# A change to a kernel

A Trainium2 kernel in raw Bass. Each change is traced through the code before it is run; then its result is given, and at the end why.

## The inputs

From the reference program:

~~~python
D_MODEL = 1024
BATCH = 1
SEQ = 512
DEPTH = 2
PLE_DIM = 256
HEAD_DIM = 64
SB_WIDTH = D_MODEL // 4
SB_HEADS = SB_WIDTH // HEAD_DIM
MLA_WIDTH = D_MODEL // 2
MLA_HEADS = MLA_WIDTH // HEAD_DIM
MLA_NOPE_DIM = 64
MLA_ROPE_DIM = 32
MLA_V_DIM = HEAD_DIM
MLA_Q_RANK = 384
MLA_KV_RANK = 256
CONV_WIDTH = D_MODEL // 4
CONV_K = 3
MIX_WIDTH = SB_WIDTH + MLA_WIDTH + CONV_WIDTH
IN_SIZES = (SB_WIDTH, SB_WIDTH, SB_WIDTH,
            MLA_Q_RANK, MLA_KV_RANK, MLA_ROPE_DIM,
            CONV_WIDTH, CONV_WIDTH, CONV_WIDTH)
IN_WIDTH = sum(IN_SIZES)
D_FF = 2816
Q_BLOCK = 128
ROPE_BASE = 10000.0
EPS = 1e-6
NEG_INF = -1e30
N_HEADS_A = 12
N_KV_A = 4
IDX_HEADS = 8
IDX_DIM = 64
IDX_ROPE_DIM = 32
TOPK_MAX = 256
DIL_PATTERNS = ((128, 1), (512, 4), (2048, 16))
HEADS_PER_DIL = 4
N_MEM_HEADS = 4
MEM_TOKENS = 256
D_FF_2 = ((8 * D_MODEL // 3 + 255) // 256) * 256
BLK = 128
ROPE_THETA = 10000.0
NEG = -1e30
A_IN = sum(A_SIZES)
B_IN = sum(B_SIZES)
def setup_inputs(seed=0):
    out = dict(first_inputs(seed))
    for name, value in second_inputs(seed + 1).items():
        if name != "x":
            out[name + "_2"] = value
    return out
def setup_inputs(seed=0):
    import zlib
    import numpy as np
    out = dict(_drawn_inputs(seed))
    spreads = {}
    factors = {'g_mla_q': 6.565,
     'g_mla_kv': 4.512,
     'g_ple_pre': 3.488,
     'l0_norm_mix_2': 7.922,
     'l0_norm_mem_2': 8.0,
     'l0_norm_ffn_2': 7.766,
     'l1_norm_mix_2': 8.0,
     'l1_norm_mem_2': 22.373,
     'l1_norm_ffn_2': 21.551}
    for name, (base, spread) in spreads.items():
        noise = np.random.default_rng([zlib.crc32(name.encode()), seed]).standard_normal(out[name].shape)
        drawn = base * np.exp(spread * noise) if base else spread * noise
        out[name] = __import__('jax').numpy.asarray(drawn.astype(out[name].dtype))
    for name, factor in factors.items():
        out[name] = (out[name] * factor).astype(out[name].dtype)
    return out
~~~

## The kernel

This version passes the check below. Parts that the changes do not touch are left out, as marked.

~~~python
from contextlib import ExitStack, contextmanager
from dataclasses import dataclass
import numpy as np
import concourse.bass as bass
from concourse import mybir
P = 128
D, S, DEPTH = 1024, 512, 2
KD = D // P
QB = S // P
PLE = 256
HD = 64
FF = 2816
# ... lines 13 to 35 left out
UP_PIECES, DOWN_PIECES = 2 * PLAIN, EARLY_PIECES + 3 * (KD - EARLY_M)
# ... lines 37 to 43 left out
V_POST1, V_POST2, V_PRE_MIX, V_POST_MIX, V_PRE2, V_PRE_PLE, V_POST_PLE, V_NEXT = range(0, 64, 8)
# ... lines 45 to 76 left out
    def full(self, s, k=1):
        self.items[s.name] = self.items.get(s.name, 0) + k
        return self._value(s) + self.credit.get(s.name, 0)
# ... lines 80 to 98 left out
def program(nc, A, trips):
# ... lines 100 to 106 left out
    def sb(name, shape, dt=F32, offset=None):
        n = int(np.prod(shape[1:])) * (2 if dt == BF16 else 4)
        o = region(-(-n // 32) * 32) if offset is None else offset
        return nc.alloc_sbuf_tensor_at(name, list(shape), dt, offset=o)
    KB = 1024
    X = sb("X", [P, KD, S])
    HHo, HLo = region(16 * KB), region(16 * KB)
    HH = sb("HH", [P, KD, S], F32R, offset=HHo)
# ... lines 115 to 118 left out
    RY = sb("RY", [P, S], offset=RYo)
# ... lines 120 to 133 left out
    VL = sb("VL", [P, NV])
# ... lines 135 to 153 left out
    DS = RY
# ... lines 155 to 175 left out
    OH = {"dsa": sb("OHa", [P, KD, S], F32R, offset=ar + 56 * KB), "dil": sb("OHb", [P, KD // 2, S], F32R, offset=ar + 56 * KB), "mla": HH}
# ... lines 177 to 196 left out
    PA, PB, PC, PD = (ctx.enter_context(nc.psum_tensor(f"ps{x}", [P, 2, S], F32)) for x in "ABCD")
    MS_Y, MS_X = PD[:, 0], PD[:, 1]
# ... lines 199 to 217 left out
    dve_step = sem("dve_step")
    act_step = sem("act_step")
    x_ready, x_held = sem("x_ready"), sem("x_held")
    hh_ready, hl_ready = sem("hh_ready"), sem("hl_ready")
# ... lines 222 to 251 left out
    pos_in, tab_saved = sem("pos_in"), sem("tab_saved")
    tab_arg, tab_ok = sem("tab_arg"), sem("tab_ok")
# ... lines 254 to 258 left out
    v_col = lambda c: VL[:, c:c + 1]
# ... lines 260 to 313 left out
    MASKED = MS_X[:, 0:P]
# ... lines 315 to 328 left out
    def heads_out(t, bank, which, group):
        end, size, c, b = out_groups(which)[group]
        if b is None:
# ... lines 332 to 401 left out
    gate_square = lambda m: YSS[:] if m == 0 else SQ[:, 1] if m == KD - 1 else MS_X
# ... lines 403 to 412 left out
    def _(sp):
# ... lines 414 to 434 left out
        def ffn(normed=True):
# ... lines 436 to 449 left out
            plain = n.now(piece_used) - UP_PIECES
            a, c, b, a2 = (raw[slots[i]][:] for i in (0, 1, 3, 4))
            v = n.room(pair_index)
            sp.wait_ge(piece_used, plain + used[0])
            part(a, v, 0, a_in)
            sp.wait_ge(piece_used, plain + used[1])
            part(c, v, 1, c_in)
            sp.wait_ge(piece_used, plain + used[2])
            part(DX, v, 2, d_in)
            part(a2, v, 0, a2_in)
            sp.wait_ge(piece_used, plain + used[3])
# ... lines 461 to 503 left out
    def _(pool):
# ... lines 505 to 528 left out
        def add_to(slot, v, j, s):
            pool.dma_start(raw[slot][:], A["ws"][bass.ds((v - 1) * 4 + j, 1)].rearrange("a p n -> p (a n)"), accum_op=ALU.add).then_inc(s, 16)
        def sums(slots, first):
# ... lines 532 to 534 left out
            pool.tensor_tensor(raw[slots[1]][:], raw[slots[1]][:], DX, ALU.add).then_inc(sum_ready, 1)
# ... lines 536 to 539 left out
            pool.tensor_tensor(raw[slots[2]][:], raw[slots[1]][:], raw[slots[0]][:], ALU.add).then_inc(sum_ready, 1)
# ... lines 541 to 545 left out
            pool.tensor_tensor(raw[slots[5]][:], raw[slots[2]][:], raw[slots[3]][:], ALU.add).then_inc(sum_ready, 1)
# ... lines 547 to 602 left out
    def _(pe):
# ... lines 604 to 610 left out
        def piece(slot, out, hi, lo, tiles, start=True, stop=True, cols=(0, P), first_tile=0, done=piece_used):
# ... lines 612 to 616 left out
            if done is not None:
                mm.then_inc(done, 1)
        def chunk_high(slot, out, k):
            w = slice(k * P, (k + 1) * P)
            pe.matmul(out, WH[slot][:, w], HH[:, k], start=k == 0, stop=False)
            pe.matmul(out, WL[slot][:, w], HH[:, k], start=False, stop=False)
# ... lines 623 to 630 left out
        def first_four(outs, fill=0):
# ... lines 632 to 640 left out
            for k in range(KD):
                pe.wait_ge(hh_ready, n.full(hh_ready))
# ... lines 643 to 650 left out
        def first_two_by_chunk(outs):
            two = [(next_slot(), out) for out in outs]
            pe.wait_ge(w_split, n.full(w_split, 2))
            for k in range(KD):
                pe.wait_ge(hh_ready, n.full(hh_ready))
# ... lines 656 to 660 left out
        def whole(out, slot=None):
            slot = next_slot() if slot is None else slot
            pe.wait_ge(w_split, n.full(w_split))
            piece(slot, out, HH, HL, KD)
        def whole_around_mean_square(out, slot):
            pe.wait_ge(w_split, n.full(w_split))
            piece(slot, out, HH, HL, KD // 2, stop=False, done=None)
            mean_square_x()
            piece(slot, out, HH[:, KD // 2:], HL[:, KD // 2:], KD // 2, start=False, first_tile=KD // 2)
        def mean_square_x():
            pe.wait_ge(cf_in, 16)
            pe.wait_ge(xsum_ready, n.full(xsum_ready))
            pe.matmul(MS_X, onen, Y[:, 0], start=True, stop=True).then_inc(xms_ready, 1)
        def first_by_piece(outs):
            for i, out in enumerate(outs):
                slot = next_slot()
                pe.wait_ge(w_split, n.full(w_split))
                for k in range(KD):
                    if i == 0:
                        pe.wait_ge(hh_ready, n.full(hh_ready))
# ... lines 681 to 696 left out
        def pair(p, slots, first=False):
# ... lines 698 to 703 left out
            product(0, slots, b0, True, HH[:, near, t0], HL[:, near, t0])
# ... lines 705 to 709 left out
            product(3, slots, b0, False, HH[:, far, t0], HL[:, far, t0])
# ... lines 711 to 713 left out
            product(5, slots, b3, False, HH[:, far, t1], HL[:, far, t1])
# ... lines 715 to 776 left out
        def embed_and_gates():
# ... lines 778 to 801 left out
            for k in range(KD):
                pe.wait_ge(hh_ready, n.full(hh_ready))
# ... lines 804 to 834 left out
        def squares(k, width=S, out=MS_X, some=None):
# ... lines 836 to 839 left out
        def project_mix():
# ... lines 841 to 844 left out
            for p in range(6, IN_A):
# ... lines 846 to 849 left out
                if p == 8:
                    squares(KKV, out=MS_X)
# ... lines 852 to 980 left out
        def dil_exchange():
            pe.wait_ge(xm_ready, n.full(xm_ready))
            for layout, at in ((0, E_TO_STEP), (1, E_TO_BLOCK)):
                mm = pe.matmul(MS_X[:, layout * P:(layout + 1) * P], exch[:, at:at + P], XM[:, layout].rearrange("p r n -> p (r n)"),
# ... lines 985 to 1015 left out
        def attend(which, last_sums=None):
# ... lines 1017 to 1022 left out
            def scores(j):
# ... lines 1024 to 1034 left out
                for s in range(last + 1):
                    for x, (h, q, segs, values, cols) in enumerate(pairs[j]):
                        qa, key, mask, at_mask, at_key, w = (q, *segs[s]) if q is not None else segs[s]
                        mm = pe.matmul(score_bank(which, 2 * j + x)[:, at_key:at_key + w], qa, key, start=s == 0,
                                       stop=s == last and mask is None, skip_group_check=True)
                for x, (h, q, segs, values, cols) in enumerate(pairs[j]):
                    for seg in segs:
                        mask, at_mask = seg[-4], seg[-3]
                        if mask is not None:
# ... lines 1044 to 1073 left out
            for j in range(len(pairs) + late + weighed_late):
# ... lines 1075 to 1078 left out
                if last_sums is not None and j == 1:
# ... lines 1080 to 1109 left out
        def memory_squares(step):
            squares(KD, MEM, out=MS_Y, some=(2 * step, 2 * step + 1))
        def next_piece(p, between=()):
# ... lines 1113 to 1115 left out
            for stop, then in (*between, (KD, None)):
                if stop > at:
                    piece(slot, PA[:, p % 2], HH[:, at:], HL[:, at:], stop - at, at == 0, stop == KD, first_tile=at,
                          done=piece_used if stop == KD else None)
                at = stop
                if then is not None:
# ... lines 1122 to 1185 left out
                    rotate(ropes[4 * g + 2 * (c - 4):4 * g + 2 * (c - 4) + 2])
                if 4 <= p < 8:
                    memory_squares(p - 4)
        def memory_heads():
            pe.wait_ge(ch_ready, n.full(ch_ready, KD))
            pe.wait_ge(cl_ready, n.full(cl_ready, KD))
            for c in range(4):
                pe.wait_ge(pj_done, n.room(pj_done))
                pe.wait_ge(w_split, n.full(w_split))
                piece(next_slot(), PA[:, c % 2, 0:MEM], NH, NL, KD)
        for layer in range(DEPTH):
            ffn(first=layer == 0)
            mean_square_y()
            n.full(x_ready, KD)
            project_mix()
            last_sums = stick_breaking_and_latent_heads()
            n.full(ol_ready, 4)
            attend("mla", last_sums)
            out_projection("mla")
            ffn()
            n.full(x_ready, 2 * KD)
            embed_and_gates()
            keep_clock(PA[:, 0], BORDER_FILL)
            mean_square_y()
            n.full(x_ready, KD)
        for kind in ("dsa", "dil"):
            if kind == "dsa":
                project_dsa()
                memory_heads()
                to_tokens("mem_dsa")
                to_tokens("dsa")
                attend("dsa")
            else:
                project_dil()
                memory_heads()
                dil_scores()
                attend("mem_dil")
                dil_weigh()
            if kind == "dsa":
                out_projection("dsa", False)
            else:
                pe.wait_ge(pt_done, n.now(pt_done))
                for m in range(KD):
                    output_room(False)
                    if m % 2 == 0:
                        pe.wait_ge(w_split, n.full(w_split))
                        held = next_slot()
                    heads_piece("dil", held, PC[:, m % 2], 4 * (m % 2), piece_used if m % 2 else part_done)
            ffn(False)
        mean_square_x()
    @block.scalar
    def _(act):
        n = Counts(act, credit, trips)
        def load(dst, src, s):
            act.dma_start(dst, src).then_inc(s, 16)
        act.sem_inc(out_free, 2)
        act.sem_inc(vt_done, 2)
        load(VALL[:], A["vec"], vec_in)
        for k in range(0, KD, 2):
            load(X[:, k:k + 2], A["x"][:, k:k + 2], x_in[k // 2])
        load(cf[:], A["cf"], cf_in)
        load(MRAW[:], A["mask"], consts_in)
        def tables_for(what):
            act.nop(nofuse=True)
            if what == LOG_EXP:
                act.preload_act_table_set(what)
            else:
                act.preload_act_table(what)
        def rstd(src, out, size, ready, extra=0.0, w=S):
            act.activation(out[:, 0:w], src[:, 0:w], ACT.Ln, scale=-1.0 / size, bias=epsc[:, 0:1]).then_inc(act_step, 1)
            act.wait_ge(act_step, n.full(act_step))
            act.activation(out[:, 0:w], out[:, 0:w], ACT.Exp, scale=-0.5, bias=0.0 if not extra else lnsc[:, 0:1]).then_inc(ready, 1)
        def embed(m):
            done = piece_used if m % 4 == 3 else part_done
            act.wait_ge(done, n.full(done))
            act.activation(PROJ[:, m], em_bank(m), ACT.Copy).then_inc(em_done, 1)
        def full(k, gain):
            act.activation(BF[:, k], X[:, k], ACT.Copy, scale=gain(k)).then_inc(bf_ready, 1)
        def pre_norm(gain, embedding=False, plain=False, before_ffn=False, down_high=None):
            for k in range(KD):
# ... lines 1266 to 1272 stand in the diff
                act.activation(x_square(k) if plain else Y[:, k], X[:, k], ACT.Square).then_inc(xs_ready, 1)
                if before_ffn:
                    full(k, gain)
                if embedding and k + 2 < KD:
                    embed(k + 2)
            if plain:
                n.full(qs_taken)
            act.wait_ge(xms_ready, n.full(xms_ready))
            rstd(MS_X, RS, D, rs_ready)
        def input_norm(gain):
            for k in range(KD):
                if k % 2 == 0:
                    act.wait_ge(x_in[k // 2], 16)
                if k >= 4:
                    act.wait_ge(hl_ready, k - 3)
                act.activation(x_bank(k), X[:, k], ACT.Copy).then_inc(x_held, 1)
                act.activation(HH[:, k], X[:, k], ACT.Copy, scale=gain(k)).then_inc(hh_ready, 1)
            for k in range(KD):
                act.activation(Y[:, k], X[:, k], ACT.Square).then_inc(xs_ready, 1)
            for k in range(KD):
                full(k, gain)
            act.wait_ge(xms_ready, n.full(xms_ready))
            rstd(MS_X, RS, D, rs_ready)
        def residual(gain, embedding=False, before_ffn=False):
            act.wait_ge(ms_ready, n.full(ms_ready))
            rstd(MS_Y, MS_Y, D, ry_ready)
            if embedding:
                act.wait_ge(tab_saved, n.full(tab_saved, 32))
                embed(0)
                embed(1)
            pre_norm(gain, embedding=embedding, before_ffn=before_ffn)
        def squares(chunks, bank, size, out, extra=0.0, w=S):
            for k, c in enumerate(chunks):
                act.wait_ge(sq_used, n.room(sq_used))
                act.activation(SQ[:, k % 2, 0:w], c, ACT.Square).then_inc(sq_ready, 1)
            act.wait_ge(sq_used, n.now(sq_used))
            rstd(bank, out, size, rc_ready, extra, w)
        def ffn(normed=True, layer=None):
            tables_for(ACT.Silu)
            slots = part_slots(normed)
            def silu(j):
                act.wait_ge(gs_ready, n.full(gs_ready))
                act.activation(GS[:, j], GS[:, j], ACT.Silu).then_inc(sg_ready, 1)
            def high(i):
                landing = (a_in, None, None, b_in, ac_in, None, d_in)[i]
                if landing is None:
                    act.wait_ge(sum_ready, n.full(sum_ready))
                else:
                    act.wait_ge(landing, n.full(landing, 16))
                act.activation(WH[slots[i]][:], DX if i == 6 else raw[slots[i]][:], ACT.Copy).then_inc(part_hi, 1)
            def quad_gate(i, bank):
                act.wait_ge(quad_scaled, n.full(quad_scaled))
                act.activation(GQ[i], bank[:, 0:HALF], ACT.Silu).then_inc(quad_silu, 1)
            hidden_made = down_made = 0
            def hidden_high(to):
                nonlocal hidden_made
                for t in range(hidden_made, to):
                    if t == 12:
                        act.wait_ge(quad_done, n.now(quad_done))
                    act.activation(HIDH[:, t], HID[:, t], ACT.Copy).then_inc(hidh_ready, 1)
                hidden_made = max(hidden_made, to)
            def down_high(to):
                nonlocal down_made
                for q in range(down_made, to):
                    j, w = q % RING, DOWN_TILES[q] * P
                    act.wait_ge(down_in[j], n.full(down_in[j], 16))
                    act.activation(WH[j][:, 0:w], raw[j][:, 0:w], ACT.Copy).then_inc(down_hi, 1)
                down_made = to
            def sums_high(i, made):
                act.wait_ge(tf_ready, n.now(tf_ready) + made)
                act.activation(TH[i][:], TF[i][:], ACT.Copy).then_inc(th_ready, 1)
            def pair(p, first=False, last=False):
                b0, b1, b2, b3 = pair_banks(p)
                if not first:
                    quad_gate(3, pair_banks(p + 1)[2])
                high(6)
                if not first:
                    high(3)
                act.wait_ge(part_used, n.full(part_used))
                act.activation(b2, b0, ACT.Copy).then_inc(seeded, 1)
# ... lines 1353 to 1395 left out
            if normed:
                load(POSI[:], A["pos" if layer is None else "pos2"], pos_in)
            if layer is not None:
# ... lines 1399 to 1407 left out
            tabs = (tabM,) if layer is None else (newF, newI)
# ... lines 1409 to 1415 left out
            if len(tabs) > 1:
                act.wait_ge(tab_ok, n.now(tab_ok))
                for k, tab in zip("FI", tabs):
                    load(saved[k], tab[:], tab_saved)
# ... lines 1420 to 1425 left out
        def outputs(pieces, early_bank=None, down_high=None):
            for m in range(KD):
                if down_high is not None and m in DOWN_AHEAD:
                    down_high(DOWN_AHEAD[m])
                if early_bank is None or m >= EARLY_M:
# ... lines 1431 to 1433 left out
                bank = PC[:, m % 2] if early_bank is None else early_bank(m)
# ... lines 1435 to 1502 left out
        def last_sums():
            act.wait_ge(sbo_ready, n.full(sbo_ready))
            for c in range(2):
                act.activation(HH[:, c], PD[:, c], ACT.Copy).then_inc(oh_ready, 1)
            for c in range(2):
                act.wait_ge(cv_ready, n.full(cv_ready))
                act.activation(HH[:, 6 + c], T[:, c], ACT.Copy).then_inc(oh_ready, 1)
        def attend(which):
# ... lines 1511 to 1535 left out
            for j in range(len(pairs) + late + weighed_late):
# ... lines 1537 to 1546 left out
                if group is not None:
# ... lines 1548 to 1554 left out
        for layer in range(DEPTH):
            act.wait_ge(vec_ok, n.full(vec_ok))
            ffn()
            residual(lambda k: v_col(V_PRE_MIX + k))
            n.full(piece_used, IN_A)
            act.wait_ge(pj_done, n.full(pj_done, 6))
            squares([PROJ[:, C_CQ + c] for c in range(KQ)], MS_Y, QR, RY, extra=1.0)
            squares([PROJ[:, C_CQ + KQ + c] for c in range(KKV)], MS_X, KVR, YSS)
            for c in range(KQ + KKV):
                act.activation(CH[:, c], PROJ[:, C_CQ + c], ACT.Copy, scale=v_col(V_MQ + c)).then_inc(ch_ready, 1)
            to_tokens("sb")
            n.full(pj_done, IN_A - 6)
            stick_breaking()
            n.full(piece_used, MH)
            attend("mla")
            outputs(1)
            residual(lambda k: v_col(V_PRE2 + k), before_ffn=True)
            ffn(layer=layer)
            residual(lambda k: v_col(V_PRE_PLE + k), embedding=True)
            n.full(piece_used, KD)
            tables_for(ACT.Sigmoid)
            for m in range(KD + 1):
                if m < KD:
                    act.wait_ge(pj_done, n.full(pj_done))
                    act.nop(nofuse=True)
                    act.activation(ple_bank(m), ple_bank(m), ACT.Sigmoid).then_inc(sg_ready, 1)
                if m > 0:
                    act.wait_ge(yb_ready, n.full(yb_ready))
                    if 2 < m < KD:
                        act.wait_ge(yss_step, n.full(yss_step))
                    act.nop(nofuse=True)
                    act.activation(gate_square(m - 1), Y[:, m - 1], ACT.Square).then_inc(ysq_ready, 1)
            n.full(yss_step)
            tables_for(LOG_EXP)
            residual(lambda k: v_col(V_NEXT + k), before_ffn=layer + 1 < DEPTH)
        for kind in ("dsa", "dil"):
            pieces = IN_DSA if kind == "dsa" else IN_DIL
            n.full(piece_used, pieces + 4)
            n.full(pj_done, pieces + 4)
            load(NRAW[:], A["mem"], mem_in)
            load(tabF[:], saved["F"], late_in)
            load(*((tabI[:], saved["I"]) if kind == "dsa" else (exch[:], A["exch"])), late_in)
            act.wait_ge(mem_in, n.full(mem_in, 16))
            squares([NRAW[:, k] for k in range(KD)], MS_Y, D, YSS, w=MEM)
            def memory_high(k):
                gain = w_col((W_MEM0 if kind == "dsa" else W_MEM1) + k)
                if kind == "dsa":
                    act.activation(NRAW[:, k], NRAW[:, k], ACT.Copy, scale=gain).then_inc(act_step, 1)
                    act.wait_ge(act_step, n.full(act_step))
                    act.activation(NH[:, k], NRAW[:, k], ACT.Copy).then_inc(ch_ready, 1)
                else:
                    act.activation(NH[:, k], NRAW[:, k], ACT.Copy, scale=gain).then_inc(ch_ready, 1)
            if kind == "dsa":
                act.wait_ge(vt_ready, n.full(vt_ready))
                act.activation(WIT[:], index_weight_bank.rearrange("p (b c) -> p b c", c=P)[:, :, 0:IDXH],
                               ACT.Copy, scale=float(IDXH ** -0.5 * HD ** -0.5)).then_inc(vt_done, 1)
                for i, (b, h) in enumerate(LOGITS):
                    bank = logit_bank(i)[:, 0:(b + 1) * P]
                    act.wait_ge(lg_ready, n.full(lg_ready))
                    act.activation(bank, bank, ACT.Relu).then_inc(lr_ready, 1)
                    if i % 3 == 2:
                        memory_high(i // 3)
            else:
                for k in range(KD):
                    memory_high(k)
            if kind == "dsa":
                to_tokens("mem_dsa")
                to_tokens("dsa")
                attend("dsa")
            else:
                dil_exponentials()
                attend("mem_dil")
                dil_weigh()
            n.full(piece_used, KD if kind == "dsa" else KD // 2)
            pre_norm(lambda k: w_col((W_FFN0 if kind == "dsa" else W_FFN1) + k), plain=True, before_ffn=True)
            down_high = ffn(False)
            pre_norm((lambda k: w_col(W_MIX1 + k)) if kind == "dsa" else None, plain=True, down_high=down_high)
    @block.vector
    def _(dve):
        n = Counts(dve, credit, trips)
        for s in (pj_done, rot_done, lr_used):
            dve.sem_inc(s, credit[s.name])
        dve.sem_inc(sq_used, 2)
        dve.sem_inc(pt_done, 2)
        selected, stepped = 0, {}
        def step(ins):
            ins.then_inc(dve_step, 1)
            dve.wait_ge(dve_step, n.full(dve_step))
        def low_part(k, gain):
            dve.wait_ge(hh_ready, n.full(hh_ready))
            dve.scalar_tensor_tensor(out=HL[:, k], in0=X[:, k], scalar=gain(k), in1=HH[:, k],
# ... lines 1646 to 1651 stand in the diff
                    dve.wait_ge(x_ready, n.now(x_ready))
                dve.scalar_tensor_tensor(out=MS_X, in0=Y[:, k], scalar=v_col(post + k), in1=MS_Y,
                                         op0=ALU.mult, op1=ALU.mult).then_inc(dve_step, 1)
                n.full(dve_step)
# ... lines 1656 to 1661 stand in the diff
                    add_pair_of_squares(k - 3, 4 if k == 5 else 2)
            low_part(KD - 1, gain)
            add_pair_of_squares(6, 2)
            dve.wait_ge(dve_step, n.now(dve_step))
            dve.tensor_tensor(Y[:, 0], Y[:, 0], Y[:, 1], ALU.add).then_inc(xsum_ready, 1)
        def add_pair_of_squares(at, more):
            dve.wait_ge(xs_ready, n.full(xs_ready, more))
            dve.wait_ge(dve_step, n.now(dve_step))
            dve.tensor_tensor(Y[:, 0:2], Y[:, 0:2], Y[:, at:at + 2], ALU.add).then_inc(dve_step, 1)
            n.full(dve_step)
        def sum_squares():
            dve.wait_ge(xs_ready, n.full(xs_ready, KD))
            step(dve.tensor_tensor(Y[:, 0:4], Y[:, 0:4], Y[:, 4:8], ALU.add))
            step(dve.tensor_tensor(Y[:, 0:2], Y[:, 0:2], Y[:, 2:4], ALU.add))
            dve.tensor_tensor(Y[:, 0], Y[:, 0], Y[:, 1], ALU.add).then_inc(xsum_ready, 1)
        def plain_residual(per, gain, early_bank=None, down_low=None):
            def sum_square(k):
                dve.wait_ge(xs_ready, n.full(xs_ready))
                if k == 0:
                    return
                if k > 1:
                    dve.wait_ge(qs_taken, n.now(qs_taken))
                ins = dve.tensor_tensor(Y[:, 0], Y[:, 0], x_square(k), ALU.add)
                if k < KD - 1:
                    ins.then_inc(qs_taken, 1)
                    n.full(qs_taken)
                else:
                    ins.then_inc(xsum_ready, 1)
            def low_and_square(k):
                if gain is not None:
                    low_part(k, gain)
                sum_square(k)
            for m in range(KD):
                if down_low is not None and m in DOWN_AHEAD:
                    down_low(DOWN_AHEAD[m])
                if early_bank is not None and m < EARLY_M:
                    if m == 0:
                        dve.wait_ge(piece_used, n.full(piece_used, EARLY_PIECES))
                elif per[m % 2]:
                    dve.wait_ge(piece_used, n.full(piece_used, per[m % 2]))
                else:
                    dve.wait_ge(part_done, n.full(part_done))
                bank = PC[:, m % 2] if early_bank is None else early_bank(m)
                dve.tensor_tensor(X[:, m], X[:, m], bank, ALU.add).then_inc(x_ready, 1)
                n.full(x_ready)
                if m > 0:
                    low_and_square(m - 1)
            low_and_square(KD - 1)
        def add_squares(m):
            dve.wait_ge(ysq_ready, n.full(ysq_ready, 2 if m == 1 else 1))
            dve.tensor_tensor(YSS[:], SQ[:, 0] if m == 1 else YSS[:], SQ[:, m % 2], ALU.add).then_inc(yss_step, 1)
            dve.wait_ge(yss_step, n.full(yss_step))
        def ffn(normed=True, embedding=False):
            dve.wait_ge(rs_ready, n.full(rs_ready))
            slots = part_slots(normed)
            near, far = slice(0, HALF_K), slice(HALF_K, KD)
            t0, t1 = tokens_of(0), tokens_of(1)
            def hidden_scaled(m):
                j = m % 2
                dve.wait_ge(piece_used, n.full(piece_used))
                dve.tensor_tensor(GS[:, j], gate_bank(m), RS[:], ALU.mult).then_inc(gs_ready, 1)
                dve.wait_ge(piece_used, n.full(piece_used))
                dve.tensor_tensor(HID[:, m], up_bank(m), RS[:], ALU.mult).then_inc(gu_free, 1)
                n.full(gu_free)
            def hidden(m):
                j = m % 2
                dve.wait_ge(gu_free, n.now(gu_free))
                dve.wait_ge(sg_ready, n.full(sg_ready))
                dve.tensor_tensor(HID[:, m], HID[:, m], GS[:, j], ALU.mult)
            def token_sum(i, a, b, sign=None):
                if sign is None:
                    ins = dve.tensor_tensor(TF[i][:], a, b, ALU.subtract)
                else:
                    dve.wait_ge(tf_ready, n.now(tf_ready))
                    ins = dve.scalar_tensor_tensor(out=TF[i][:], in0=a, scalar=sign, in1=b, op0=ALU.mult, op1=ALU.subtract)
                ins.then_inc(tf_ready, 1)
                n.full(tf_ready)
            def sums_low(i):
                dve.wait_ge(tf_ready, n.now(tf_ready))
                dve.wait_ge(th_ready, n.full(th_ready))
# ... lines 1742 to 1761 left out
            def pair(p, at, prev=None, last=False):
                b0, b1, b2, b3 = pair_banks(p)
                near_at, far_at = bass.ds(at, 1), bass.ds(at + PAIRS, 1)
                finish = last_quad(p + 1, bass.ds(at + PAIRS - 1, 1)) if prev is not None else None
                low(2)
                if finish is None:
                    hidden(2)
                low(6)
                if finish is not None:
# ... lines 1771 to 1788 left out
                dve.tensor_tensor(b1, b2, DS[:], ALU.add).then_inc(left_read, 1)
# ... lines 1790 to 1796 left out
                step(dve.tensor_tensor(b3, b3, DS[:], ALU.add))
# ... lines 1798 to 1842 left out
            if embedding:
# ... lines 1844 to 1851 left out
            step(dve.tensor_copy(POSF[:], POSI[:]))
            for i, (inv, tab) in enumerate(((1, newF), (2, newI)) if embedding else ((0, tabM),)):
# ... lines 1854 to 1857 left out
        def outputs(down_low=None):
            for m in range(1, KD - 1):
                if down_low is not None and (m == 1 or m in DOWN_AHEAD):
# ... lines 1861 to 1883 left out
        def stick_breaking_and_latent_heads():
            def softplus(i):
# ... lines 1886 to 1888 left out
                dve.scalar_tensor_tensor(out=SBL[:, i % 2, sb_part(i)], in0=sb_bank(i), scalar=0.0, in1=sb_exp(i),
                                         op0=ALU.max, op1=ALU.add).then_inc(zsp_ready, 1)
            def latent_pieces(m):
# ... lines 1892 to 1895 left out
                if m % 2 == 1:
                    dve.tensor_tensor(QM[:, c], PC[:, 0], RY[:], ALU.mult)
                    ins = dve.tensor_tensor(PROJ[:, c], PC[:, 1], YSS[:], ALU.mult)
                else:
                    if c < 2:
                        dve.tensor_tensor(QM[:, 4 + c], PC[:, 1], RY[:], ALU.mult)
                    ins = dve.tensor_tensor(PROJ[:, C_SV + c], PC[:, 0], YSS[:], ALU.mult)
# ... lines 1903 to 1921 left out
        def convolution_step(c, k):
            b, g, h = PROJ[:, C_CONV + c], PROJ[:, C_CONV + 2 + c], PROJ[:, C_CONV + 4 + c]
            y = T[:, c]
            tap = lambda k: v_col(V_CONV + 2 * k + c)
            if k > 0:
                dve.wait_ge(dve_step, n.now(dve_step))
            if k == 0:
                ins = dve.tensor_tensor(g, g, h, ALU.mult)
            elif k == 1:
                ins = dve.tensor_scalar(y, g, tap(2), None, ALU.mult)
            elif k == 2:
                ins = dve.scalar_tensor_tensor(out=y[:, 1:], in0=g[:, :S - 1], scalar=tap(1), in1=y[:, 1:], op0=ALU.mult, op1=ALU.add)
            elif k == 3:
                ins = dve.scalar_tensor_tensor(out=y[:, 2:], in0=g[:, :S - 2], scalar=tap(0), in1=y[:, 2:], op0=ALU.mult, op1=ALU.add)
# ... lines 1936 to 1940 left out
        def turn(ropes, bank=None, first=0):
            for v, (src, rows, tab, perm) in enumerate(ropes):
                dve.wait_ge(rot_ready, n.full(rot_ready))
                got = (PC[:, (first + v) % 2] if bank is None else bank)[0:rows]
                dve.tensor_tensor(got, got, tab[0:rows, 1], ALU.mult).then_inc(dve_step, 1)
                n.full(dve_step)
                step(dve.tensor_tensor(src[0:rows], src[0:rows], tab[0:rows, 0], ALU.mult))
                dve.tensor_tensor(src[0:rows], src[0:rows], got, ALU.add).then_inc(rot_done, 1)
                n.full(rot_done)
        def latent_low(c):
            dve.wait_ge(ch_ready, n.full(ch_ready))
            dve.scalar_tensor_tensor(out=CL[:, c], in0=PROJ[:, C_CQ + c], scalar=v_col(V_MQ + c), in1=CH[:, c],
                                     op0=ALU.mult, op1=ALU.subtract).then_inc(cl_ready, 1)
        def attend(which, steps=None):
            pairs = pairs_of(which)
            ahead, late, weighed_late = ahead_of(which)
            def peak(j):
# ... lines 1958 to 1960 left out
                dve.tensor_reduce(stat[:, at:at + 2, 0:1], score_banks(which, j)[:, :, 0:w], AX.X, ALU.max,
                                  negate=True).then_inc(nm_ready, 2)
            def normalize(j):
                at = 2 * j % 8
                dve.wait_ge(p_exp, n.full(p_exp, 2))
                step(dve.reciprocal(stat[:, at:at + 2, 2:3], stat[:, at:at + 2, 1:2]))
# ... lines 1967 to 1969 left out
            for j in range(len(pairs) + late + weighed_late):
                if j < len(pairs):
                    peak(j)
                if steps is not None:
# ... lines 1974 to 1981 left out
                if group is not None:
# ... lines 1983 to 1986 left out
        def dil_peaks():
            for j, (c, b) in enumerate(DIL_PAIRS):
# ... lines 1989 to 1991 left out
                for x in range(2):
                    if b > 0:
                        ins = dve.tensor_reduce(both[:, x], banks[:, x], AX.X, ALU.max, negate=True)
                    else:
                        dve.tensor_reduce(both[:, x, 0], banks[:, x, 0, P:2 * P], AX.X, ALU.max, negate=True)
                        ins = dve.tensor_reduce(both[:, x, 1], banks[:, x, 1], AX.X, ALU.max, negate=True)
# ... lines 1998 to 2005 left out
        def dil_gather(layout):
            if layout == 1:
                dve.wait_ge(x_got, n.full(x_got))
            src, col = (MS_X[:, P:2 * P], E_STEP) if layout == 0 else (MS_X[:, 0:P], E_BLOCK)
            got = src.rearrange("p (a k h n) -> p a k h n", a=QB, k=2, h=4)
            out = XT[:, layout].rearrange("p k (h a) -> p a k h", a=QB)
            for i in range(QB):
# ... lines 2013 to 2015 left out
                else:
                    ins = dve.scalar_tensor_tensor(out=out, in0=got[:, :, :, :, i], scalar=one, in1=out, op0=ALU.mult, op1=ALU.add)
                step(ins)
        def dil_differences():
            dve.sem_inc(x_taken, 1)
            step(dve.tensor_tensor(XN[:], ST[:, :, 0], XT[:, :, 0], ALU.min))
            dve.tensor_tensor(XD[:, 0], XN[:], ST[:, :, 0], ALU.subtract)
            dve.tensor_tensor(XD[:, 1], XN[:], XT[:, :, 0], ALU.subtract).then_inc(xd_ready, 1)
        def dil_factors():
            dve.wait_ge(xe_ready, n.full(xe_ready))
            step(dve.tensor_tensor(XN[:], XD[:, 0], ST[:, :, 1], ALU.mult))
            step(dve.tensor_tensor(XF[:], XD[:, 1], XT[:, :, 1], ALU.mult))
            step(dve.tensor_tensor(XN[:], XN[:], XF[:], ALU.add))
            step(dve.reciprocal(XN[:], XN[:]))
            step(dve.tensor_tensor(XF[:], XD[:, 0], XN[:], ALU.mult))
# ... lines 2031 to 2070 left out
            dve.wait_ge(piece_used, n.full(piece_used))
            dve.tensor_tensor(KVM[:, c], PA[:, c % 2, 0:MEM], YSS[:, 0:MEM], ALU.mult).then_inc(pj_done, 1)
            n.full(pj_done)
        def logit(i):
            b, h = LOGITS[i]
            w = (b + 1) * P
            dve.wait_ge(lr_ready, n.full(lr_ready))
            got = logit_bank(i)[:, 0:w]
            if h == 0:
                ins = dve.tensor_scalar(score[b][:], got, WIT[:, b, h:h + 1], None, ALU.mult)
            else:
                ins = dve.scalar_tensor_tensor(out=score[b][:], in0=got, scalar=WIT[:, b, h:h + 1],
                                               in1=score[b][:], op0=ALU.mult, op1=ALU.add)
            ins.then_inc(lr_used, 1)
            dve.wait_ge(lr_used, n.full(lr_used))
            if h == 0:
                if b == 1:
                    dve.wait_ge(mask_ready, n.full(mask_ready))
                d = score[b][:, b * P:w]
                step(dve.tensor_tensor(d, d, MASKED, ALU.add))
        def selection_step(b, k):
            dve.wait_ge(dve_step, stepped[b])
            if k % 2 == 0:
                ins = dve.max(top8[:, b], score[b][:])
            else:
                ins = dve.match_replace(score[b][:], top8[:, b], score[b][:], TAKEN)
            ins.then_inc(dve_step, 1)
            stepped[b] = n.full(dve_step)
            if k == 2 * TOPK // 8 - 1:
                dve.wait_ge(dve_step, stepped[b])
                dve.tensor_scalar(SEL[b][:], score[b][:], TAKEN / 2, NEG, ALU.is_gt, ALU.mult).then_inc(sel_ready, 1)
        def selection_steps(count):
            nonlocal selected
            for _ in range(min(count, len(SELECTION) - selected)):
                selection_step(*SELECTION[selected])
                selected += 1
        def angle(inv, tab, t):
            x, y = ARG[:, 0], ARG[:, 1]
            quarter, shift = ((0.25, np.pi / 2), (0.0, 0.0))[t]
            step(dve.tensor_scalar(x, POSF[:], w_col(W_INV + inv), None, ALU.mult))
            step(dve.tensor_scalar(y, x, 1.0 / TWO_PI, quarter, ALU.mult, ALU.add))
            step(dve.tensor_scalar(y, y, ROUND, None, ALU.add))
            step(dve.tensor_scalar(y, y, ROUND, None, ALU.subtract))
            for part in (PI_A, PI_B, PI_C):
                step(dve.scalar_tensor_tensor(out=x, in0=y, scalar=-part, in1=x, op0=ALU.mult, op1=ALU.add))
            step(dve.tensor_scalar(x, x, float(shift), 3.14159250, ALU.add, ALU.min))
            dve.tensor_scalar(tab[:, t], x, -3.14159250, None, ALU.max).then_inc(tab_arg, 1)
            dve.wait_ge(tab_arg, n.full(tab_arg))
        dve.memset(epsc[:], EPS).then_inc(consts_ok, 1)
        dve.wait_ge(vec_in, 16)
        for k in range(KD):
            dve.wait_ge(x_held, n.full(x_held))
            dve.wait_ge(hh_ready, n.full(hh_ready))
            dve.scalar_tensor_tensor(out=HL[:, k], in0=x_bank(k), scalar=w_col(W_FIRST + k), in1=HH[:, k],
                                     op0=ALU.mult, op1=ALU.subtract).then_inc(hl_ready, 1)
            n.full(hl_ready)
        sum_squares()
        dve.wait_ge(cf_in, 16)
        dve.wait_ge(consts_in, 16)
        for ins in (dve.memset(lnsc[:], float(np.log(MQ ** -0.5))),
                    dve.tensor_copy(mb[:], MRAW[:]), dve.tensor_copy(identb[:], ident)):
            ins.then_inc(dve_step, 1)
            n.full(dve_step)
        dve.wait_ge(dve_step, n.now(dve_step))
        with n.loop(DEPTH) as layer:
            dve.wait_ge(hl_ready, n.now(hl_ready))
            dve.wait_ge(bf_ready, n.now(bf_ready) + KD)
            dve.nop(nofuse=True)
            dve.tensor_scalar(VL[:, 0:16], VALL[:, bass.ds(layer * NV, 16)], 0.5, None, ALU.mult)
            dve.tensor_scalar(VL[:, 16:], VALL[:, bass.ds(layer * NV + 16, NV - 16)], 1.0, None, ALU.mult).then_inc(vec_ok, 1)
            dve.wait_ge(vec_ok, n.full(vec_ok))
            ffn()
            dve.wait_ge(tab_ok, n.full(tab_ok, 2))
            residual(V_POST1, lambda k: v_col(V_PRE_MIX + k))
            dve.wait_ge(rs_ready, n.full(rs_ready))
            project_mix()
            stick_breaking_and_latent_heads()
            attend("mla")
            n.full(piece_used, KD)
            outputs()
            residual(V_POST_MIX, lambda k: v_col(V_PRE2 + k))
            ffn(embedding=True)
            n.full(tab_ok, 4)
            residual(V_POST2, lambda k: v_col(V_PRE_PLE + k))
            n.full(piece_used, 2)
            n.full(part_done, 6)
            dve.wait_ge(rs_ready, n.full(rs_ready))
            dve.wait_ge(em_done, n.full(em_done, KD))
            for m in range(KD + 1):
                if m < KD:
                    dve.wait_ge(piece_used, n.full(piece_used))
                    dve.nop(nofuse=True)
                    dve.tensor_tensor(ple_bank(m), ple_bank(m), RS[:], ALU.mult).then_inc(pj_done, 1)
                    n.full(pj_done)
                if m > 0:
                    dve.wait_ge(sg_ready, n.full(sg_ready))
                    dve.nop(nofuse=True)
                    dve.tensor_tensor(Y[:, m - 1], ple_bank(m - 1), PROJ[:, m - 1], ALU.mult).then_inc(yb_ready, 1)
                    n.full(yb_ready)
                if m >= 3:
                    dve.wait_ge(ysq_ready, n.full(ysq_ready, 2 if m == 3 else 1))
                    dve.tensor_tensor(YSS[:], YSS[:], gate_square(m - 2), ALU.add).then_inc(yss_step, 1)
                    dve.wait_ge(yss_step, n.full(yss_step))
            n.full(ysq_ready)
            residual(V_POST_PLE, lambda k: v_col(V_NEXT + k))
        for kind in ("dsa", "dil"):
            dve.wait_ge(rs_ready, n.full(rs_ready))
            if kind == "dsa":
                for p in range(6):
                    take(kind, p)
                dve.wait_ge(late_in, n.full(late_in, 32))
                ropes = rope_list("idx")
                turn(ropes[:2])
                take(kind, 6)
                turn(ropes[2:4])
                take(kind, 7)
                turn(ropes[4:])
                dve.tensor_copy(SEL[0][:], mb[:, M_CAUSAL:M_CAUSAL + P]).then_inc(sel_ready, 1)
                selected, stepped = 0, {b: n.now(dve_step) for b in range(QB)}
                def logits(i):
                    logit(i)
                    logit(i + 1)
                ropes = rope_list("dsa")
                logits(0)
                for p in range(INDEX, INDEX + 4):
                    i = 6 * (p - INDEX) + 2
                    logits(i)
                    logits(i + 2)
                    take(kind, p)
                    if i + 4 < len(LOGITS):
                        logits(i + 4)
                    turn([ropes[p - INDEX]], MS_Y)
                    selection_steps(3 if p > INDEX else 0)
                for p in range(INDEX + 4, IN_DSA):
                    turned_chunk = p - INDEX < 8
                    selection_steps(5 if turned_chunk else 9)
                    take(kind, p)
                    if turned_chunk:
                        turn([ropes[p - INDEX]], MS_Y)
                n.full(ch_ready, KD)
                for c in range(4):
                    selection_steps(4)
                    take_memory(c)
                selection_steps(3)
                attend("dsa", lambda j: 1 if j == 1 else 0 if j < 4 else 2 if j < 12 else 1)
                assert selected == len(SELECTION)
            else:
                for p in range(4):
                    take(kind, p)
                dve.wait_ge(late_in, n.full(late_in, 32))
                ropes = rope_list("dil")
                lows = 0
                for p in range(4, 8):
                    take(kind, p)
                    g, c = p // 6, p % 6
                    if g < 3 and c >= 4:
                        turn(ropes[4 * g + 2 * (c - 4):4 * g + 2 * (c - 4) + 2])
                for p in range(8, IN_DIL):
                    take(kind, p)
                    g, c = p // 6, p % 6
                    if g < 3 and c >= 4:
                        turn(ropes[4 * g + 2 * (c - 4):4 * g + 2 * (c - 4) + 2])
                    elif p in MEMORY_AT:
                        memory_low(kind, (lows, lows + 1))
                        lows += 2
                for c in range(4):
                    take_memory(c)
# ... lines 2238 to 2244 left out
        for k in range(KD):
            dve.scalar_tensor_tensor(out=Y[:, k], in0=X[:, k], scalar=w_col(W_FINAL + k), in1=RS[:],
# ... lines 2247 to 2397 left out
~~~

## The check

Each version is built for the chip and then run in the instruction-level simulator with its race detector on. The run must end, and the outputs must be finite and agree with the reference within bounds. A version can fail by a data race, a semaphore race, a deadlock, NaN or inf, wrong values, a read of memory that it has not written, or a refusal by the build. The simulator fills memory that was never written with NaN and refuses most reads of bytes that still belong to an earlier tile.

## Change 1, to the kernel above

~~~diff
--- before.py
+++ after.py
@@ -1266,7 +1266,7 @@
                 if down_high is not None and k in DOWN_AHEAD:
                     down_high(DOWN_AHEAD[k])
                 act.wait_ge(x_ready, n.full(x_ready))
-                if gain is not None:
+                if gain is not None and (plain or k > 0):
                     act.activation(HH[:, k], X[:, k], ACT.Copy, scale=gain(k)).then_inc(hh_ready, 1)
                 if plain and 3 <= k:
                     act.wait_ge(qs_taken, n.full(qs_taken))
@@ -1646,6 +1646,7 @@
                                      op0=ALU.mult, op1=ALU.subtract).then_inc(hl_ready, 1)
             n.full(hl_ready)
         def residual(post, gain):
+            step(dve.tensor_scalar(RY[:], X[:, 0], gain(0), None, ALU.mult))
             dve.wait_ge(ry_ready, n.full(ry_ready))
             for k in range(KD):
                 if k > 0:
@@ -1656,6 +1657,9 @@
                 if k > 0:
                     low_part(k - 1, gain)
                 dve.wait_ge(dve_step, n.now(dve_step))
+                if k == 0:
+                    dve.scalar_tensor_tensor(out=HH[:, 0], in0=MS_X, scalar=gain(0), in1=RY[:],
+                                             op0=ALU.mult, op1=ALU.add).then_inc(hh_ready, 1)
                 dve.tensor_tensor(X[:, k], X[:, k], MS_X, ALU.add).then_inc(x_ready, 1)
                 n.full(x_ready)
                 if k in (5, 7):
~~~

### Trace

1. Hunks in diff order.
   - Scalar `pre_norm`: the k = 0 write of `HH[:, 0]` and its `hh_ready` increment go when `plain` is false.
   - Vector `residual` head: a `step` writes `RY[:]` ([128, 512] fp32) from `X[:, 0]` and `gain(0)`, adding one `dve_step`.
   - Vector `residual`, k = 0: a `scalar_tensor_tensor` writes `HH[:, 0]` from `MS_X` and `RY`, and increments `hh_ready`.

2. Does every removed increment get one replacement? Non-plain `pre_norm` is reached through Scalar's `residual`, four times per layer (V_PRE_MIX, V_PRE2, V_PRE_PLE, V_NEXT). Vector's `residual` is also called four times with the same gains. The two plain calls after the loop, in "dsa" and "dil", keep Scalar's k = 0 write, and Vector uses `plain_residual` there. `input_norm` keeps all eight. With base B, each residual still ends at B + 8: one from Vector, seven from Scalar.

3. Can an increment by Scalar meet the wait meant for Vector's? `low_part(0)` runs in trip k = 1 and waits for `hh_ready` at B + 1. Only after that does Vector issue the `X[:, 1]` addition that raises `x_ready` for the second time. Scalar's k = 1 copy waits for that value, so B + 2 cannot precede B + 1. In the middle trip k = 4, `low_part(3)` waits for B + 4, still one behind. At the end `low_part(7)` waits for B + 8, so the next residual starts from a settled count.

4. Does Vector or PE hang on the moved increment? The new write needs `ry_ready` and `dve_step`, neither of which depends on `hh_ready` of this residual. Scalar at k = 0 waits for `x_ready`, which follows on Vector's queue, and then squares `X[:, 0]`. No cycle forms.

5. Is the data visible? `RY` is written through `step`, which waits for completion. `MS_X` for k = 0 increments `dve_step`, and `dve.wait_ge(dve_step, n.now(dve_step))` stands before the new instruction. The Trainium skill's VectorE page says queue drain alone does not make a same-engine read after write safe; here both producers have waits. `X[:, 0]` was loaded behind `x_in[0]`, which Scalar awaited before `x_held`; later versions were completed by waits on `x_ready`.

6. Who still uses `HH[:, 0]`? Scalar raises `ry_ready` only after `ms_ready`, and PE raises `ms_ready` after the preceding projection work. The skill's PSUM page states that matmuls complete in program order, so earlier PE readers are finished. Scalar's earlier uses precede its `rstd` on a strict FIFO. Vector's own earlier reads in `low_part` precede the new `RY` write on its queue, and `step` waits for that write.

7. Who still uses `RY` when it is overwritten before `ry_ready`? `DS = RY`; the printed `DS` readers are Vector instructions in `pair`. Scalar writes `RY` in the latent `squares`, signalled by `rc_ready`, and `latent_pieces` reads it on Vector well before `outputs()`. The first residual also has a `tab_ok` wait ahead of it; the one at V_POST2 has only `n.full(tab_ok, 4)`. Does another tensor share `RYo`? The lines defining `RYo` and much of `DS` traffic are left out. No printed non-Vector access overlaps this early write; the exposure stays limited to those lines.

8. Are the operands legal? The new instruction has one PSUM tensor (`MS_X`) and one SBUF tensor (`RY`), with a [128, 1] scalar. That satisfies the PSUM page's limit of one PSUM tensor input on VectorE. All start at partition 0. `HH` is F32R, written directly by the instruction; the output is SBUF, so PSUM's narrow-write rule is irrelevant.

9. Are values right? `MS_X` is the increment Y·post·MS_Y. The new result is gain·increment + gain·X_old, equal to gain·X_new up to rounding. `low_part(0)` runs after `x_ready` is awaited at k = 1 and stores gain·X_new − HH, so the low part absorbs that rounding. `MS_X` is overwritten at k = 1 only after the wait for k = 0's `x_ready`.

10. Do counts elsewhere shift? The added `dve_step` is counted by `n.full` within `step`; printed waits on that semaphore are Vector's own, using `n.now` or `n.full`.

11. The riskiest new access is the early write of `RY`; its printed users run earlier on Vector's queue. The `HH[:, 0]` write is closed by `ry_ready`, and the mixed `hh_ready` increments by `low_part(0)`. A pass is forecast, with a race on an unprinted alias of `RYo` as the remaining doubt.

Verdict before the run: it passes the check (chance of passing: 75 in 100).

### Result

The version failed with a data race.

~~~text
RaceCondition: Single-core race (core 0)
WRITE(HH_50) without proper synchronization with prior op READ(newF_165) that updates tab_saved to 16, but this WRITE only waited on tab_saved >= 0. The prior op is SDMA packets on HWDGE queue of Activation (qActDynamicHW) engines 0,1,2,3,4,5,6,7,8,9,10,11,12,13,14,15 (#10 on engine 0).
Prior Instruction I-19770 : ACT DMACopy wait:S[tab_ok]>=6 out=[dt.float32@table_F_set:[[1024, 128], [1, 1024]]] in=[dt.float32@newF_165_set:[[1024, 128], [1, 1024]]] queue=qActDynamicHW mode=Copy oob_is_err=True cce_op=AluOpType.bypass single_packet=False ant_dge_precooked=True  update:S[tab_saved]+=16
Current Instruction I-25041 : DVE TensorScalarPtr wait:S[dve_step]>=R[DVE_tmp_25038] out=[dt.float32r@HH_50_set:[[4096, 128], [1, 512]]] in=[dt.float32@psD_set+512:[[1024, 128], [1, 512]], dt.float32@VL_63_set+40:[[75, 128], [1, 1]], dt.float32@RY_53_set:[[512, 128], [1, 512]]] op0=AluOpType.mult reverse0=False op1=AluOpType.add reverse1=False apply_transpose=False is_tensor_scalar_addr=False is_scalar_tensor_tensor=True is_tensor_tensor_scan=False negate_second_output=False  update:S[hh_ready]++1
~~~

## Trying a fix

The Activation-queue DMA that reads `newF` into `saved` brings `tab_saved` to 16. Vector's new write of `HH[:, 0]` overlaps those bytes and inherits only `tab_saved >= 0`. Its scalar at `VL` column 40 is `V_PRE_PLE`, so this is the embedding residual. There Scalar raises `ry_ready` in `rstd` first, then waits for `tab_saved` plus 32, then runs `embed(0)` and `embed(1)`; its old copy followed all three. Moving the k = 0 write to Vector bypassed them, and `low_part(0)` and PE's first `hh_ready` wait lost them too. The repair must put both saves before `ry_ready`. Moving the whole block ahead of `rstd` does that without a new wait and also restores the order behind both embeds. No other residual has such a block.

~~~diff
--- before.py
+++ after.py
@@ -1296,9 +1296,9 @@
         def residual(gain, embedding=False, before_ffn=False):
             act.wait_ge(ms_ready, n.full(ms_ready))
-            rstd(MS_Y, MS_Y, D, ry_ready)
             if embedding:
                 act.wait_ge(tab_saved, n.full(tab_saved, 32))
                 embed(0)
                 embed(1)
+            rstd(MS_Y, MS_Y, D, ry_ready)
             pre_norm(gain, embedding=embedding, before_ffn=before_ffn)
         def squares(chunks, bank, size, out, extra=0.0, w=S):
~~~

`ry_ready` now follows the full count of `tab_saved` and both embeds, and Vector waits for it before writing `HH[:, 0]`. No count changes. The new risk is a deadlock, if the left-out PE embedding code needs a residual step of Vector before its first two outputs; those are likely independent. The early `RY` write at V_POST_PLE has not been reached by the run and is a smaller doubt. Chance of passing: 82 in 100.

The patched version passed the check.

The run confirms the moved block: no race, and no deadlock, over which the forecast had only guessed about left-out PE lines. The patched version was not run on a chip. It cures the race but adds more order than the message asks for: everything that Vector's residual at V_POST2 does below its wait for `ry_ready`, not just the write of `HH[:, 0]`, now follows both saves and both embeds. Nor must a repair put the saves before `ry_ready`, as the text before the run said: a wait of Vector's own for the full count of `tab_saved`, above the new write at V_POST2, would order that write too.

## Why change 1 failed

The rule is the one on the Trainium skill's DMA page: only the full completion count of a DMA's semaphore shows that it has finished, and its issue on the Activation queue does not hold back a compute instruction until it has finished. Before the change, Scalar's own wait for both saves stood above its `HH[:, 0]` copy.

On a chip nothing would order them in the failing version either: a late DMA could store `HH` data in `saved["F"]`, later loaded into `tabF`. That corruption was not run.

The trace in hindsight. Step 6 went wrong. It asked "Who still uses `HH[:, 0]`?" but answered only for PE, Scalar and Vector, leaving out DMAs and other tensors in the same bytes. Step 11 then said "The `HH[:, 0]` write is closed by `ry_ready`", assuming that signal carried every order the old writer had. The placement of `newF` is unprinted, but the lost wait is visible in the printed Scalar `residual`.

Step 7 noticed that `n.full(tab_ok, 4)` only counts at V_POST2, yet applied it to `RY`. The doubt about `RYo` named the wrong buffer: the patched version keeps the early `RY` write at all four calls, still above Vector's wait for `ry_ready`, and the check accepts it. Step 11 is also wrong that the printed users of `RY` all run on Vector's queue: Scalar writes it in the latent `squares`, as step 7 had noted.

The `hh_ready` counts of the residuals in steps 2 and 3 hold. Step 2 is loose on the plain calls: `pre_norm` with `plain=True` runs four times after the loop, twice for each kind, and the last has `None` for its gain and so writes no `HH`; the change leaves all four as they were.

To carry over. When a write moves to another engine, list every wait that stood before it on the old engine, DMA completions included. For each one that the write needs, check that the new engine either makes that wait or waits on a signal raised after it. A signal raised above one of those waits does not carry it.
